# A change to a kernel

A Trainium2 kernel in Tile. Each change is traced through the code before it is run; then its result is given, and at the end why.

## The reference

~~~python
import math
import jax, jax.numpy as jnp
from jax import lax
import numpy as np
D_MODEL = 1024
BATCH = 1
SEQ = 1024
DEPTH = 1
DA_HEADS = 4
DA_HEAD_DIM = 64
DA_Q_BLOCK = 128
SW_HEADS = 8
SW_KV_HEADS = 2
SW_HEAD_DIM = 64
SW_WINDOW = 128
D_FF = 2816
CONV_WIDTH = 3
EPS = 1e-6
NEG_INF = -1e30
N_BRANCHES = 2
DA_QK_WIDTH = DA_HEADS * 2 * DA_HEAD_DIM
DA_V_WIDTH = DA_HEADS * 2 * DA_HEAD_DIM
SW_Q_WIDTH = SW_HEADS * SW_HEAD_DIM
SW_KV_WIDTH = SW_KV_HEADS * SW_HEAD_DIM
IN_SPLITS = (DA_QK_WIDTH, DA_QK_WIDTH, DA_V_WIDTH, SW_Q_WIDTH, SW_KV_WIDTH, SW_KV_WIDTH, D_MODEL, D_MODEL)
IN_COLS = 3 * DA_QK_WIDTH + SW_Q_WIDTH + 2 * SW_KV_WIDTH + N_BRANCHES * D_MODEL
kernel_name = "hybrid_diffattn_swa_sinks_convffn"
def rmsnorm(x, w):
    xf = x.astype(jnp.float32)
    y = xf * lax.rsqrt(jnp.mean(xf * xf, axis=-1, keepdims=True) + EPS)
    return (y * w.astype(jnp.float32)).astype(x.dtype)
def alibi_slopes(n_heads):
    h = jnp.arange(1, n_heads + 1, dtype=jnp.float32)
    return jnp.exp2(-8.0 * h / n_heads)
def split_cols(proj):
    idx = []
    acc = 0
    for w in IN_SPLITS[:-1]:
        acc += w
        idx.append(acc)
    return jnp.split(proj, idx, axis=-1)
def diff_attention(q, k, v, lam, lam_init, subln_w):
    B, S, _ = q.shape
    H, d = DA_HEADS, DA_HEAD_DIM
    nb = S // DA_Q_BLOCK
    q = q.reshape(B, S, H, 2, d)
    k = k.reshape(B, S, H, 2, d)
    v = v.reshape(B, S, H, 2 * d)
    slopes = alibi_slopes(H)
    qb = jnp.moveaxis(q.reshape(B, nb, DA_Q_BLOCK, H, 2, d), 1, 0)
    key_pos = jnp.arange(S)
    scale = d ** -0.5
    def block(args):
        q_blk, i = args
        s = jnp.einsum('bqhcd,bshcd->bhcqs', q_blk, k, preferred_element_type=jnp.float32) * scale
        q_pos = i * DA_Q_BLOCK + jnp.arange(DA_Q_BLOCK)
        dist = q_pos[:, None] - key_pos[None, :]
        logits = s - slopes[:, None, None, None] * dist.astype(jnp.float32)
        logits = jnp.where(dist >= 0, logits, NEG_INF)
        p = jax.nn.softmax(logits, axis=-1)
        a = p[:, :, 0] - lam * p[:, :, 1]
        return jnp.einsum('bhqs,bshe->bqhe', a.astype(v.dtype), v)
    o = lax.map(block, (qb, jnp.arange(nb)))
    o = jnp.moveaxis(o, 0, 1).reshape(B, S, H, 2 * d)
    o = rmsnorm(o, subln_w) * (1.0 - lam_init)
    return o.reshape(B, S, H * 2 * d)
def sliding_window_attention(q, k, v, sinks):
    B, S, _ = q.shape
    W, KVH, d = SW_WINDOW, SW_KV_HEADS, SW_HEAD_DIM
    G = SW_HEADS // KVH
    nb = S // W
    qb = q.reshape(B, nb, W, KVH, G, d)
    def windows(t):
        tb = t.reshape(B, nb, W, KVH, d)
        tpad = jnp.concatenate([jnp.zeros_like(tb[:, :1]), tb], axis=1)
        return jnp.concatenate([tpad[:, :-1], tpad[:, 1:]], axis=2)
    kw, vw = windows(k), windows(v)
    s = jnp.einsum('bnqkgd,bnskd->bnkgqs', qb, kw, preferred_element_type=jnp.float32) * (d ** -0.5)
    q_loc = jnp.arange(W) + W
    k_loc = jnp.arange(2 * W)
    dist = q_loc[:, None] - k_loc[None, :]
    key_abs = jnp.arange(nb)[:, None] * W + k_loc[None, :] - W
    valid = ((dist >= 0) & (dist < W))[None, :, :] & (key_abs >= 0)[:, None, :]
    slopes = alibi_slopes(SW_HEADS).reshape(KVH, G)
    logits = s - slopes[:, :, None, None] * dist.astype(jnp.float32)
    logits = jnp.where(valid[None, :, None, None], logits, NEG_INF)
    sink = jnp.broadcast_to(sinks.astype(jnp.float32).reshape(KVH, G, 1, 1), logits.shape[:-1] + (1,))
    p = jax.nn.softmax(jnp.concatenate([logits, sink], axis=-1), axis=-1)[..., :-1]
    o = jnp.einsum('bnkgqs,bnskd->bnqkgd', p.astype(v.dtype), vw)
    return o.reshape(B, S, KVH * G * d)
def conv_ffn(xn, w_up, conv_w, conv_b, w_down):
    S = xn.shape[1]
    u = xn @ w_up
    upad = jnp.pad(u, ((0, 0), (CONV_WIDTH - 1, 0), (0, 0)))
    c = conv_b
    for j in range(CONV_WIDTH):
        c = c + upad[:, j:j + S] * conv_w[j]
    gate, val = jnp.split(c, 2, axis=-1)
    return (jax.nn.silu(gate) * val) @ w_down
def setup_inputs(seed: int = 0) -> dict:
    key = jax.random.key(seed)
    ks = jax.random.split(key, 18)
    f32 = jnp.float32
    nrm = lambda k, shape, s: jax.random.normal(k, shape, f32) * s
    return {
        "x": nrm(ks[0], (BATCH, SEQ, D_MODEL), 1.0),
        "norm_mix_w": 1.0 + nrm(ks[1], (DEPTH, D_MODEL), 0.02),
        "w_in": nrm(ks[2], (DEPTH, D_MODEL, IN_COLS), D_MODEL ** -0.5),
        "lambda_q1": nrm(ks[3], (DEPTH, DA_HEAD_DIM), 0.1),
        "lambda_k1": nrm(ks[4], (DEPTH, DA_HEAD_DIM), 0.1),
        "lambda_q2": nrm(ks[5], (DEPTH, DA_HEAD_DIM), 0.1),
        "lambda_k2": nrm(ks[6], (DEPTH, DA_HEAD_DIM), 0.1),
        "subln_w": 1.0 + nrm(ks[7], (DEPTH, 2 * DA_HEAD_DIM), 0.02),
        "sinks": nrm(ks[8], (DEPTH, SW_HEADS), 0.5),
        "w_br_da": nrm(ks[9], (DEPTH, DA_V_WIDTH, D_MODEL), DA_V_WIDTH ** -0.5),
        "w_br_sw": nrm(ks[10], (DEPTH, SW_Q_WIDTH, D_MODEL), SW_Q_WIDTH ** -0.5),
        "w_mix_out": nrm(ks[11], (DEPTH, D_MODEL, D_MODEL), D_MODEL ** -0.5),
        "norm_ffn_w": 1.0 + nrm(ks[12], (DEPTH, D_MODEL), 0.02),
        "w_up": nrm(ks[13], (DEPTH, D_MODEL, 2 * D_FF), D_MODEL ** -0.5),
        "conv_w": nrm(ks[14], (DEPTH, CONV_WIDTH, 2 * D_FF), CONV_WIDTH ** -0.5),
        "conv_b": nrm(ks[15], (DEPTH, 2 * D_FF), 0.02),
        "w_down": nrm(ks[16], (DEPTH, D_FF, D_MODEL), D_FF ** -0.5),
        "norm_final_w": 1.0 + nrm(ks[17], (D_MODEL,), 0.02),
    }
def reference(x, norm_mix_w, w_in, lambda_q1, lambda_k1, lambda_q2, lambda_k2, subln_w, sinks,
              w_br_da, w_br_sw, w_mix_out, norm_ffn_w, w_up, conv_w, conv_b, w_down, norm_final_w):
    for l in range(DEPTH):
        lam_init = 0.8 - 0.6 * math.exp(-0.3 * l)
        xn = rmsnorm(x, norm_mix_w[l])
        proj = xn @ w_in[l]
        da_q, da_k, da_v, sw_q, sw_k, sw_v, g_da, g_sw = split_cols(proj)
        lam = (jnp.exp(jnp.sum(lambda_q1[l].astype(jnp.float32) * lambda_k1[l].astype(jnp.float32)))
               - jnp.exp(jnp.sum(lambda_q2[l].astype(jnp.float32) * lambda_k2[l].astype(jnp.float32)))
               + lam_init)
        y_da = diff_attention(da_q, da_k, da_v, lam, lam_init, subln_w[l])
        y_sw = sliding_window_attention(sw_q, sw_k, sw_v, sinks[l])
        merged = jax.nn.sigmoid(g_da) * (y_da @ w_br_da[l]) + jax.nn.sigmoid(g_sw) * (y_sw @ w_br_sw[l])
        x = x + merged @ w_mix_out[l]
        xn = rmsnorm(x, norm_ffn_w[l])
        x = x + conv_ffn(xn, w_up[l], conv_w[l], conv_b[l], w_down[l])
    return rmsnorm(x, norm_final_w)
_drawn_inputs = setup_inputs
def setup_inputs(seed=0):
    import zlib
    import numpy as np
    out = dict(_drawn_inputs(seed))
    spreads = {}
    factors = {'norm_mix_w': 3.219,
     'lambda_q1': 4.548,
     'lambda_k1': 3.298,
     'lambda_q2': 64.0,
     'subln_w': 6.116,
     'sinks': 32.133,
     'norm_ffn_w': 4.194,
     'conv_b': 4.136,
     'norm_final_w': 8.241}
    for name, (base, spread) in spreads.items():
        noise = np.random.default_rng([zlib.crc32(name.encode()), seed]).standard_normal(out[name].shape)
        drawn = base * np.exp(spread * noise) if base else spread * noise
        out[name] = __import__('jax').numpy.asarray(drawn.astype(out[name].dtype))
    for name, factor in factors.items():
        out[name] = (out[name] * factor).astype(out[name].dtype)
    return out
~~~

## The kernel

This version passes the check below. Parts that the changes do not touch are left out, as marked.

~~~python
import math
from contextlib import ExitStack
import numpy as np
import concourse.bass as bass
import concourse.tile as tile
from concourse import mybir
from concourse.masks import make_identity
F32 = mybir.dt.float32
F32R = mybir.dt.float32r
AF = mybir.ActivationFunctionType
ALU = mybir.AluOpType
PSUM = bass.MemoryType.PSUM
DRAM = bass.MemoryType.DRAM
P = 128
D = 1024
T = 1024
KC = D // P
NB = T // P
H2 = 512
# ... lines 20 to 25 stand in the diff
NVEC = C_LAM + 256
class Trunk:
    def __init__(self, tc, ins, out):
        self.tc, self.nc = tc, tc.nc
        (self.xT, self.w_in, self.w_br, self.w_mix, self.w_up, self.w_dn,
         self.vecs_d, self.bias_d) = ins
# ... lines 32 to 50 stand in the diff
        nc.scalar.copy(wh, raw)
        wl = self.tl(pool, [P, nk, P], "wl", F32R)
        nc.vector.tensor_tensor(wl, raw, wh.bitcast(F32), ALU.subtract)
        return wh, wl
    def mm3_both(self, ps, w, act, kcs=range(KC), late=(), o=0, between=None):
        kcs = list(kcs)
        early = [k for k in kcs if k not in late]
        for ks in (early, list(late)):
            for hf in range(2):
                if hf == 1 and ks is early and between:
                    between()
                if ks:
                    self.mm3(ps[:, hf * H2:(hf + 1) * H2], w, act, hf, ks, ks[0] == kcs[0], ks[-1] == kcs[-1], o)
    def mm3(self, ps, w, act, half, kcs=range(KC), first=True, last=True, o=0):
        nc = self.nc
        wh, wl = w
        kcs = list(kcs)
        for n, kc in enumerate(kcs):
            ah, al = act(kc, half)
            nc.tensor.matmul(ps, wh[:, kc + o, :], ah, start=first and n == 0, stop=False)
            nc.tensor.matmul(ps, wh[:, kc + o, :], al, start=False, stop=False)
            nc.tensor.matmul(ps, wl[:, kc + o, :], ah, start=False, stop=last and n == len(kcs) - 1)
    def col_sums(self, ps, sqs, n, c0):
        for b in range(n):
            for k, sq in enumerate(sqs):
                self.nc.tensor.matmul(ps[:, c0 + b:c0 + b + 1], sq[:, b * P:(b + 1) * P], self.ones,
                                      start=k == 0, stop=k == len(sqs) - 1)
    def rstd_cols(self, ssq_ps, n, width):
        nc = self.nc
        ms = self.tl(self.st, [P, 8], "ms")
        nc.vector.tensor_scalar(ms[:, :n], ssq_ps[:, :n], 1.0 / width, EPS, ALU.mult, ALU.add)
        rs = self.tl(self.st, [P, 8], "rs")
        nc.gpsimd.tensor_tensor(rs[:, :n], ms[:, :n], self.mhalf[:, :n], ALU.pow)
        return rs
    def spread(self, ps, rs, b0, n=4):
        for b in range(n):
            self.nc.tensor.transpose(ps[:, b * P:(b + 1) * P], rs[:, b0 + b:b0 + b + 1].to_broadcast([P, P]), self.ident)
    def run(self):
        nc, tc = self.nc, self.tc
        with ExitStack() as ctx:
            self.cp = ctx.enter_context(tc.tile_pool(name="cp", bufs=1))
            self.st = ctx.enter_context(tc.tile_pool(name="st", bufs=4))
            self.dp = ctx.enter_context(tc.tile_pool(name="dp", bufs=1, space=DRAM))
            self.ident = self.cp.tile([P, P], F32, name="ident")
            make_identity(nc, self.ident)
            self.ones = self.cp.tile([P, 1], F32, name="ones")
            nc.gpsimd.memset(self.ones, 1.0)
            self.mhalf = self.cp.tile([P, 8], F32, name="mhalf")
            nc.gpsimd.memset(self.mhalf, -0.5)
            self.vecs = self.cp.tile([P, NVEC], F32, name="vecs")
            warm = self.cp.tile([P, 1], F32, name="warm")
            nc.scalar.activation(warm, self.ones, AF.Exp)
# ... lines 103 to 113 stand in the diff
    def plan(self):
        unit = [[(h, "q"), (4 + h, "k"), (8 + h, "v")] for h in range(4)]
        unit += [[(12, "q"), (13, "q"), (16, "k"), (17, "v")], [(14, "q"), (15, "q")]]
        self.unit = unit
        gates = [(18 + m, "g") for m in range(16)]
        ngates = (2, 1, 2, 1, 3, 4)
        self.back = []
        order = [m for m, _ in unit[0]]
        for u in range(6):
            g = [gates.pop(0) for _ in range(ngates[u])]
            nxt = unit[u + 1] if u < 5 else []
            chunks = g[:1] + nxt + g[1:]
            order += [m for m, _ in chunks]
            self.back.append([(m, k, u + 1, hf) for m, k in chunks for hf in range(2)])
        self.back.append([(m, k, 6, hf) for m, k in gates for hf in range(2)])
# ... lines 129 to 147 stand in the diff
        with ExitStack() as ctx:
            e = ctx.enter_context
            self.xctx = ExitStack()
            self.xp = self.xctx.enter_context(tc.tile_pool(name="xp", bufs=1, side="right", reuse_waits="tile"))
            self.ap = e(tc.tile_pool(name="ap", bufs=1, side="right", reuse_waits="tile"))
            self.fpool = e(tc.tile_pool(name="fyp", bufs=1, side="right", reuse_waits="tile"))
            ap = self.gpool = self.ap
            self.xh, self.xl = {}, {}
            self.xact = lambda kc, hf: (self.xh[kc, hf], self.xl[kc, hf])
            ssq = self.tl(self.psT, [P, H2], "t")
            xr, accs = {}, []
            for hf in range(2):
                for kc in range(KC):
                    xr[kc] = self.tl(ap, [P, H2], "L", bufs=4)
                    nc.sync.dma_start(xr[kc], self.xT[kc, :, hf * H2:(hf + 1) * H2])
                    if hf == 0 and kc == 0:
                        self.wq.append(self.load_w(*self.wsrc.pop(0)))
                    wcol = self.vecs[:, C_NM + kc:C_NM + kc + 1]
                    h = self.xp.tile([P, H2], F32R, name=f"xh{kc}_{hf}")
                    nc.scalar.mul(h, xr[kc], wcol)
                    l = self.xp.tile([P, H2], F32R, name=f"xl{kc}_{hf}")
                    nc.vector.scalar_tensor_tensor(l, xr[kc], wcol, h.bitcast(F32), ALU.mult, ALU.subtract)
                    self.xh[kc, hf], self.xl[kc, hf] = h, l
                    if kc == 0:
                        acc = self.tl(ap, [P, H2], "u", bufs=9)
                        nc.scalar.activation(acc, xr[kc], AF.Square)
                    else:
                        sq = self.tl(ap, [P, H2], "u", bufs=9)
                        nc.scalar.activation(sq, xr[kc], AF.Square)
                        nc.vector.tensor_tensor(acc, acc, sq, ALU.add)
                    if hf == 0 and kc == 5:
                        self.wq.append(self.load_w(*self.wsrc.pop(0)))
                accs.append(acc)
            first = []
            for n in range(3):
                w = self.next_w()
                if n < 2:
                    ps = self.tl(self.psS, [P, T], "sc")
                    hv = [ps[:, :H2], ps[:, H2:]]
                else:
                    hv = [self.tl(self.psG, [P, H2], "g") for _ in range(2)]
                for hf in range(2):
                    self.mm3(hv[hf], w, self.xact, hf)
                    if n == 1:
                        self.col_sums(ssq, [accs[hf]], 4, hf * 4)
                if n == 1:
                    rs = self.rstd_cols(ssq, 8, D)
                if n == 2:
                    for hf in range(2):
                        ps = self.tl(self.psT, [P, H2], "t")
                        self.spread(ps, rs, hf * 4)
                        nc.vector.tensor_copy(self.rstd[:, hf * H2:(hf + 1) * H2], ps)
                first.append(hv)
            lt = self.tl(ap, [P, 64], "g", bufs=2)
            ls = self.st.tile([P, 4], F32, name="ls")
            for c in range(2):
                a = C_LAM + 128 * c
                nc.vector.tensor_tensor(lt, self.vecs[:, a:a + 64], self.vecs[:, a + 64:a + 128], ALU.mult)
                nc.vector.tensor_reduce(ls[:, c:c + 1], lt, axis=mybir.AxisListType.X, op=ALU.add)
            nc.scalar.activation(ls[:, 2:4], ls[:, 0:2], AF.Exp)
            self.neglam = self.cp.tile([P, 1], F32, name="neglam")
            nc.vector.tensor_tensor(self.neglam, ls[:, 3:4], ls[:, 2:3], ALU.subtract)
            nc.vector.tensor_scalar(self.neglam, self.neglam, LAM_INIT, None, ALU.subtract)
            self.nsink = self.cp.tile([P, 8], F32, name="nsink")
            nc.vector.tensor_scalar(self.nsink, self.vecs[:, C_SINK:C_SINK + 8], -1.0, None, ALU.mult)
            self.subw = self.cp.tile([P, 1], F32, name="subw")
            nc.vector.tensor_scalar(self.subw, self.vecs[:, C_SUB:C_SUB + 1], 1.0 - LAM_INIT, None, ALU.mult)
# ... lines 215 to 217 left out
            for n, hv in reversed(list(enumerate(first))):
# ... lines 219 to 222 left out
            def back(u, n):
                for _ in range(n):
                    if self.back[u]:
                        self.back_half(*self.back[u].pop(0), held)
            later = []
            st = None
            for u in range(6):
# ... lines 230 to 235 left out
                for i in range(NB):
# ... lines 237 to 244 left out
                    back(u, -(-len(self.back[u]) // (NB - i)))
                    self.flush(1)
                    if later:
                        later.pop(0)()
# ... lines 249 to 253 left out
            self.flush(0)
    def store(self, dst, src):
        self.stores.append((dst, src))
    def flush(self, keep):
        while len(self.stores) > keep:
            self.nc.scalar.dma_start(*self.stores.pop(0))
# ... lines 260 to 263 left out
        ps = self.tl(self.psG, [P, H2], "g")
# ... lines 265 to 332 left out
    def da_step(self, h, i, st, aT):
# ... lines 334 to 337 left out
        wp = (w + 255) // 256 * 256
        pr, rr = [], []
        for c in range(2):
            sc = self.tl(self.psS, [P, T], "sc")
# ... lines 342 to 359 left out
        for j0 in range(0, i + 1, 4):
# ... lines 361 to 364 left out
            hi, lo = aT[j0 // 4, 0], aT[j0 // 4, 1]
            nc.scalar.copy(hi[:, :nj, qo:qo + P], ps[:, :nj, :])
            nc.vector.tensor_tensor(lo[:, :nj, qo:qo + P], ps[:, :nj, :], hi[:, :nj, qo:qo + P].bitcast(F32), ALU.subtract)
    def da_av(self, h, r, aT, y):
        nc = self.nc
        vh, vl = self.vhl
        ps = self.tl(self.psT, [P, H2], "t")
        nj = 2 * r + 2
        for j in range(nj):
            hi, lo = aT[j // 4, 0][:, j % 4, :], aT[j // 4, 1][:, j % 4, :]
# ... lines 375 to 378 left out
    def da_norm(self, h, y):
        nc, ap = self.nc, self.ap
        sqs = []
        for hf in range(2):
            sqs.append(self.tl(ap, [P, H2], "sq", bufs=1))
            nc.scalar.activation(sqs[hf], y[:, hf * H2:(hf + 1) * H2], AF.Square)
            if hf == 0:
                ssq = self.tl(self.psT, [P, H2], "t")
                self.col_sums(ssq, sqs, 4, 0)
        box = []
        def sums():
            self.col_sums(ssq, sqs[1:], 4, 4)
            box.append(self.rstd_cols(ssq, 8, P))
        def half(hf):
            ps = self.tl(self.psT, [P, H2], "t")
            self.spread(ps, box[0], hf * 4)
            yy = y[:, hf * H2:(hf + 1) * H2]
            nc.vector.scalar_tensor_tensor(yy, yy, self.subw, ps, ALU.mult, ALU.mult)
            if hf == 1:
                self.store(self.yd[h], y)
        return [sums, lambda: half(0), lambda: half(1)]
    def sw_v(self, v32):
        nc = self.nc
        self.vsw = [self.tl(self.ap, [P, 4, 2, 2, 64], "v", F32R, bufs=3) for _ in range(2)]
        for n, t in enumerate(self.vsw):
            ps = self.tl(self.psT, [P, 4, 2, 64], "t")
            for b in range(4):
                nc.tensor.transpose(ps[:, b], v32[:, (4 * n + b) * P:(4 * n + b + 1) * P], self.ident)
            nc.scalar.copy(t[:, :, :, 0, :], ps)
            for g in range(2):
                nc.vector.tensor_tensor(t[:, :, g, 1, :], ps[:, :, g, :], t[:, :, g, 0, :].bitcast(F32), ALU.subtract)
    def sw_step(self, g, n, st):
        nc, ap = self.nc, self.ap
        q, k = st
        k0 = max(n - 1, 0) * P
        w = P if n == 0 else 256
        bo = T + (P if n == 0 else 0)
        sc = self.tl(self.psS, [P, 4, 256], "sc")
        s = self.tl(self.st, [P, 4, 4], "sw", bufs=4)
        L = self.tl(ap, [P, 4, 256], "L", bufs=4)
        for h in range(4):
            for part in range(2):
                nc.tensor.matmul(sc[:, h, :], q[h][:, n * P:(n + 1) * P], k[part][:, k0:k0 + 256], start=part == 0, stop=part == 1)
        for h in range(4):
            slope = 2.0 ** -(4 * g + h + 1)
            nc.vector.tensor_tensor_reduce(L[:, h, :w], sc[:, h, :w], self.bias[:, bo:bo + w], slope, 3e38, ALU.add, ALU.min, s[:, 0, h:h + 1])
        sink = self.vecs[:, C_SINK + 4 * g:C_SINK + 4 * g + 4]
        nc.vector.tensor_tensor(s[:, 0, :], s[:, 0, :], self.nsink[:, 4 * g:4 * g + 4], ALU.min)
        nc.vector.tensor_tensor(s[:, 1, :], s[:, 0, :], sink, ALU.add)
        nc.scalar.activation(s[:, 1, :], s[:, 1, :], AF.Exp)
        for h in range(4):
            nc.scalar.activation(L[:, h, :w], L[:, h, :w], AF.Exp, bias=s[:, 0, h:h + 1], scale=-1.0, accum_out=s[:, 2, h:h + 1])
        nc.vector.tensor_tensor(s[:, 2, :], s[:, 2, :], s[:, 1, :], ALU.add)
        nc.vector.reciprocal(s[:, 3, :], s[:, 2, :])
        for h in range(4):
            nc.vector.tensor_scalar(L[:, h, :w], L[:, h, :w], s[:, 3, h:h + 1], None, ALU.mult)
        po = self.tl(self.psT, [P, H2], "t")
        nblk = w // P
        parts = []
        for b in range(nblk):
            ps = self.tl(self.psT, [P, 4, P], "t")
# ... lines 440 to 442 left out
            hi, lo = pt[:, 0], pt[:, 1]
            nc.scalar.copy(hi, ps)
            nc.vector.tensor_tensor(lo, ps, hi.bitcast(F32), ALU.subtract)
            parts.append((hi, lo))
        for b, (hi, lo) in enumerate(parts):
            kb = k0 // P + b
            va = self.vsw[kb // 4][:, kb % 4, g]
            for m, pt in enumerate((hi, lo)):
                nc.tensor.matmul(po, va, pt, start=b == 0 and m == 0, stop=b == nblk - 1 and m == 1)
        t = self.tl(ap, [P, 4, P], "g", bufs=2)[0:64]
        nc.scalar.copy(t, po[64:128].rearrange("p (h q) -> p h q", h=4))
# ... lines 454 to 456 left out
        for e in range(2):
            nc.vector.tensor_tensor(y[64 * e:64 * e + 64], pv[:, :, e], tv[:, :, e], ALU.add)
        self.store(self.yd[4 + 2 * g:6 + 2 * g, :, n * P:(n + 1) * P].rearrange("c p q -> p c q"), y)
    def rest(self):
        nc, tc = self.nc, self.tc
        with ExitStack() as ctx:
            e = ctx.enter_context
            mctx = ExitStack()
            mh, ml = [], []
            with ExitStack() as bctx:
                yrp = bctx.enter_context(tc.tile_pool(name="yrp", bufs=2, reuse_waits="tile"))
                yp = bctx.enter_context(tc.tile_pool(name="yp", bufs=1, reuse_waits="tile"))
                bp = self.gpool = bctx.enter_context(tc.tile_pool(name="bp", bufs=2, reuse_waits="tile"))
                yh, yl = [], []
                for c in range(8):
                    if self.back[6]:
                        self.back_half(*self.back[6].pop(0), None)
# ... lines 474 to 477 left out
                    nc.scalar.copy(a, r)
                    nc.vector.tensor_tensor(b, r, a.bitcast(F32), ALU.subtract)
                    yh.append(a)
                    yl.append(b)
                yact = [lambda kc, hf, o=o: (yh[o + kc][:, hf * H2:(hf + 1) * H2], yl[o + kc][:, hf * H2:(hf + 1) * H2]) for o in (0, 4)]
                for b in self.back[6]:
                    self.back_half(*b, None)
                self.xctx.close()
                mp = mctx.enter_context(tc.tile_pool(name="mp", bufs=1, side="right", reuse_waits="tile"))
                for m in range(KC):
                    w = self.next_w()
                    gs = []
                    for br in range(2):
                        g = self.tl(bp, [P, T], "gr", bufs=4)
                        nc.sync.dma_start(g, self.gd[8 * br + m])
                        nc.gpsimd.tensor_tensor(g, g, self.rstd, ALU.mult)
                        nc.scalar.activation(g, g, AF.Sigmoid)
                        gs.append(g)
                    ps = self.tl(self.psS, [P, T], "sc")
                    self.mm3_both(ps, w, yact[0], range(4))
                    nc.vector.tensor_tensor(gs[0], gs[0], ps, ALU.mult)
                    for hf in range(2):
                        ps = self.tl(self.psG, [P, H2], "g")
                        self.mm3(ps, w, yact[1], hf, range(4), o=4)
                        g = gs[1][:, hf * H2:(hf + 1) * H2]
                        nc.vector.tensor_tensor(g, g, ps, ALU.mult)
                    (nc.vector if m == KC - 1 else nc.gpsimd).tensor_tensor(gs[0], gs[0], gs[1], ALU.add)
                    a = mp.tile([P, T], F32R, name=f"mh{m}")
                    b = mp.tile([P, T], F32R, name=f"ml{m}")
                    nc.scalar.copy(a, gs[0])
# ... lines 508 to 657 stand in the diff
def _cols(v):
    return np.ascontiguousarray(v.reshape(-1, P).T)
def _bias():
    p = np.arange(P, dtype=np.float32)[:, None]
    d = 896 + p - np.arange(T, dtype=np.float32)[None, :]
    da = np.where(d >= 0, d, np.float32(NEGMASK))
    d = 128 + p - np.arange(256, dtype=np.float32)[None, :]
    sw = np.where((d >= 0) & (d < 128), d, np.float32(NEGMASK))
    return np.concatenate([da, sw], 1).astype(np.float32)
def kernel(x, norm_mix_w, w_in, lambda_q1, lambda_k1, lambda_q2, lambda_k2, subln_w, sinks,
           w_br_da, w_br_sw, w_mix_out, norm_ffn_w, w_up, conv_w, conv_b, w_down, norm_final_w):
    import concourse.bacc as _bacc
# ... lines 670 to 675 left out
    cw = a(conv_w)[0].reshape(3, 2 * NF, P).transpose(2, 1, 0).reshape(P, -1)
    vecs = np.concatenate(
        [_cols(a(norm_mix_w)[0]), _cols(a(norm_ffn_w)[0]), _cols(a(norm_final_w)), _cols(a(conv_b)[0]), cw,
         a(subln_w)[0].reshape(P, 1), qs, rep(sinks), rep(lambda_q1), rep(lambda_k1), rep(lambda_q2), rep(lambda_k2)], 1)
    ins = {
        "xT": np.ascontiguousarray(a(x)[0].T).reshape(KC, P, T),
        "w_in": _chunks(a(w_in)[0]),
        "w_br": _chunks(np.concatenate([a(w_br_da)[0], a(w_br_sw)[0]], 0)),
        "w_mix": _chunks(a(w_mix_out)[0]),
        "w_up": _chunks(a(w_up)[0]),
        "w_down": _chunks(a(w_down)[0]),
        "vecs": np.ascontiguousarray(vecs),
# ... lines 688 to 691 left out
    for name, v in ins.items():
        arrays[f"in_{name}"] = v
        args.append(nc.dram_tensor(f"in_{name}", v.shape, mybir.dt.from_np(v.dtype), kind="ExternalInput").ap())
    out = nc.dram_tensor("out_T", (KC, P, T), F32, kind="ExternalOutput").ap()
# ... lines 696 to 699 left out
    return np.ascontiguousarray(got.reshape(D, T).T).reshape(1, T, D)
~~~

## The check

Each version is built for the chip and then run in the instruction-level simulator with its race detector on. The run must end, and the outputs must be finite and agree with the reference within bounds. A version can fail by a data race, a semaphore race, a deadlock, NaN or inf, wrong values, a read of memory that it has not written, or a refusal by the build. The simulator fills memory that was never written with NaN and refuses most reads of bytes that still belong to an earlier tile. Tile gives a tile its slot at its first write; tiles of one tag take their slots in the order in which the code first writes them, while other ready work may be reordered; a deadlock over slots is found when the kernel is built.

## Change 1, to the kernel above

~~~diff
--- before.py
+++ after.py
@@ -20,6 +20,8 @@
 DFF = 2816
 NF = DFF // P
 EPS = 1e-6
+RAW = 3
+DOWN = ((0, 8), (8, 15), (15, 22))
 LAM_INIT = 0.2
 NEGMASK = 1e30
 C_NM, C_NF, C_NO, C_CB, C_CW, C_SUB, C_QS, C_SINK, C_LAM = 0, 8, 16, 24, 68, 200, 201, 205, 213
@@ -32,19 +34,44 @@
         self.out = out
         self.uid = 0
         self.stores = []
+        self.uw = None
     def name(self, s):
         self.uid += 1
         return f"{s}_{self.uid}"
     def tl(self, pool, shape, tag, dt=F32, **kw):
         return pool.tile(shape, dt, tag=tag, name=self.name(tag), **kw)
     def next_w(self):
-        while len(self.wq) < 2 and self.wsrc:
+        while len(self.wq) < 2 and self.wsrc and (self.wsrc[0][1] != "pair" or self.uw or not self.wq):
             src, nk = self.wsrc.pop(0)
-            self.wq.append(self.load_w(src, nk))
+            self.wq.append(self.load_pair(src) if nk == "pair" else self.load_w(src, nk))
         return self.wq.pop(0)
+    def load_pair(self, j):
+        nc = self.nc
+        g = self.tl(self.wp, [P, 2, 4, P], "raw", bufs=RAW)
+        nc.sync.dma_start(g.rearrange("p a k c -> p (a k) c"), self.w_up[j])
+        v = self.tl(self.wp, [P, 2, 4, P], "raw", bufs=RAW) if j == 0 else self.tl(self.uw, [P, 2, 4, P], "rv", bufs=1)
+        nc.sync.dma_start(v.rearrange("p a k c -> p (a k) c"), self.w_up[j + NF])
+        sa = self.tl(self.uw, [P, 2, 4, P], "sf", bufs=2)
+        sb = self.tl(self.uw, [P, 2, 4, P], "sf", bufs=2)
+        tt = (nc.vector if j == 0 else nc.gpsimd).tensor_tensor
+        tt(sa[:, 0], v[:, 0], v[:, 1], ALU.add)
+        tt(sa[:, 1], sa[:, 0], g[:, 0], ALU.subtract)
+        tt(sb[:, 0], g[:, 0], v[:, 0], ALU.subtract)
+        tt(sb[:, 1], g[:, 1], sa[:, 1], ALU.subtract)
+        ops = {}
+        for pool, h, l, src, names in ((self.wp, "wh", "wl", g, ("A11", "A12")), (self.uw, "sh", "sl", sa, ("S1", "S2")),
+                                       (self.uw, "sh", "sl", sb, ("S3", "S4")), (self.wp, "wh", "wl", v[:, 1:2], ("A22",))):
+            n = len(names)
+            hi = self.tl(pool, [P, n, 4, P], h, F32R)
+            nc.scalar.copy(hi, src)
+            lo = self.tl(pool, [P, n, 4, P], l, F32R)
+            nc.vector.tensor_tensor(lo, src, hi.bitcast(F32), ALU.subtract)
+            for i, name in enumerate(names):
+                ops[name] = hi[:, i], lo[:, i]
+        return ops
     def load_w(self, src, nk=KC, pool=None):
         nc = self.nc
-        raw = self.tl(self.wp, [P, nk, P], "raw", bufs=3)
+        raw = self.tl(self.wp, [P, nk, P], "raw", bufs=RAW)
         nc.sync.dma_start(raw.rearrange("p (m k) c -> p m k c", m=src.shape[1]) if len(src.shape) == 4 else raw, src)
         pool = pool or self.wp
         wh = self.tl(pool, [P, nk, P], "wh", F32R)
@@ -103,11 +130,14 @@
             nc.scalar.dma_start(self.vecs, self.vecs_d)
             self.rstd = self.cp.tile([P, T], F32, name="rstd")
             self.gd = self.dp.tile([16, P, T], F32, name="gd")
+            self.x2d = self.dp.tile([8, P, T], F32, name="x2d")
+            self.hd = self.dp.tile([NF, P, T], F32, name="hd")
             self.yd = self.dp.tile([8, P, T], F32, name="yd")
             self.wp = ctx.enter_context(tc.tile_pool(name="wp", bufs=2))
-            self.psS = ctx.enter_context(tc.tile_pool(name="psS", bufs=2, space=PSUM))
-            self.psG = ctx.enter_context(tc.tile_pool(name="psG", bufs=2, space=PSUM))
-            self.psT = ctx.enter_context(tc.tile_pool(name="psT", bufs=2, space=PSUM))
+            self.pctx = ExitStack()
+            self.psS = self.pctx.enter_context(tc.tile_pool(name="psS", bufs=2, space=PSUM))
+            self.psG = self.pctx.enter_context(tc.tile_pool(name="psG", bufs=2, space=PSUM))
+            self.psT = self.pctx.enter_context(tc.tile_pool(name="psT", bufs=2, space=PSUM))
             self.plan()
             self.attention()
             self.rest()
@@ -129,19 +159,12 @@
         order += [m for m, _ in gates]
         src = [(self.w_in[m], KC) for m in order]
         src += [(self.w_br[m], KC) for m in range(KC)]
-        src += [(self.w_mix[m], KC) for m in range(KC)]
-        self.groups = [list(range(a, b)) for a, b in ((0, 4), (4, 8), (8, 12), (12, 16), (16, 18), (18, 22))]
-        dn = lambda g: [(self.w_dn[m, :, g[0]:g[0] + len(g), :], len(g)) for m in range(KC)]
-        pend = None
-        for gi, g in enumerate(self.groups):
-            for n, j in enumerate(g):
-                src.append((self.w_up[j], KC))
-                if gi < len(self.groups) - 1 and n == 0 and pend:
-                    src += dn(pend)
-                src.append((self.w_up[j + NF], KC))
-            if gi == len(self.groups) - 1:
-                src += dn(pend)
-            pend = g
+        self.mix_order = [m for k in range(4) for m in (k, k + 4)]
+        src += [(self.w_mix[m], KC) for m in self.mix_order]
+        src += [(j, "pair") for j in range(NF)]
+        self.down_order = [[(0, 0), (0, 1), (1, 0), (1, 1), (0, 2), (1, 2)] + [(m, c) for m in range(2, KC) for c in range(3)],
+                           [(m, c) for m in range(KC) for c in range(3)]]
+        src += [(self.w_dn[m, :, DOWN[c][0]:DOWN[c][1], :], DOWN[c][1] - DOWN[c][0]) for o in self.down_order for m, c in o]
         self.wsrc, self.wq = src, []
     def attention(self):
         nc, tc = self.nc, self.tc
@@ -508,150 +531,211 @@
                     nc.vector.tensor_tensor(b, gs[0], a.bitcast(F32), ALU.subtract)
                     mh.append(a)
                     ml.append(b)
-            x2p = e(tc.tile_pool(name="x2p", bufs=1, reuse_waits="tile"))
-            wctx = ExitStack()
-            fp = wctx.enter_context(tc.tile_pool(name="fp", bufs=1, reuse_waits="tile"))
-            self.x2 = []
-            fh, fl = [], []
-            with ExitStack() as bctx:
-                xtp = bctx.enter_context(tc.tile_pool(name="xtp", bufs=2, side="right", reuse_waits="tile"))
-                actx = ExitStack()
-                accp = actx.enter_context(tc.tile_pool(name="accp", bufs=1, reuse_waits="tile"))
-                acc = accp.tile([P, T], F32, name="acc")
-                mact = lambda kc, hf: (mh[kc][:, hf * H2:(hf + 1) * H2], ml[kc][:, hf * H2:(hf + 1) * H2])
-                for m in range(KC):
-                    xr = self.tl(xtp, [P, T], "xr")
-                    nc.sync.dma_start(xr, self.xT[m])
-                    w = self.next_w()
-                    ps = self.tl(self.psS, [P, T], "sc")
-                    self.mm3_both(ps, w, mact, late=(KC - 1,) if m == 0 else ())
-                    x2 = x2p.tile([P, T], F32, name=f"x2_{m}")
-                    nc.vector.tensor_tensor(x2, ps, xr, ALU.add)
-                    wcol = self.vecs[:, C_NF + m:C_NF + m + 1]
-                    a = fp.tile([P, T], F32R, name=f"fh{m}")
-                    b = fp.tile([P, T], F32R, name=f"fl{m}")
-                    nc.scalar.mul(a, x2, wcol)
-                    nc.vector.scalar_tensor_tensor(b, x2, wcol, a.bitcast(F32), ALU.mult, ALU.subtract)
-                    self.x2.append(x2)
-                    fh.append(a)
-                    fl.append(b)
-                    if m == 0:
-                        nc.scalar.activation(acc, x2, AF.Square)
-                    else:
-                        sq = self.tl(xtp, [P, T], "sq", bufs=1)
-                        nc.scalar.activation(sq, x2, AF.Square)
-                        nc.gpsimd.tensor_tensor(acc, acc, sq, ALU.add)
-            mctx.close()
-            self.fact = lambda kc, hf: (fh[kc][:, hf * H2:(hf + 1) * H2], fl[kc][:, hf * H2:(hf + 1) * H2])
-            with ExitStack() as fctx:
-                self.hp = fctx.enter_context(tc.tile_pool(name="hp", bufs=6, side="right", reuse_waits="tile"))
-                self.tp = fctx.enter_context(tc.tile_pool(name="tp", bufs=2, side="right", reuse_waits="tile"))
-                ups = [self.up_product(0)]
-                ssq = self.tl(self.psT, [P, H2], "t")
-                self.col_sums(ssq, [acc], NB, 0)
-                rs = self.rstd_cols(ssq, 8, D)
-                def spread():
+            self.mix(mh, ml, mctx)
+            self.hidden()
+            self.down()
+    def split(self, hi, lo, src):
+        self.nc.scalar.copy(hi, src)
+        self.nc.vector.tensor_tensor(lo, src, hi.bitcast(F32), ALU.subtract)
+        return hi, lo
+    def mix(self, mh, ml, mctx):
+        nc, tc = self.nc, self.tc
+        self.fctx = ExitStack()
+        xc = self.fctx.enter_context(tc.tile_pool(name="xc", bufs=1, reuse_waits="tile"))
+        self.B = {}
+        xt = {(n, k, p): xc.tile([P, H2], F32R, name=f"{n}_{k}{p}") for n in ("B11", "B21", "T1", "T3", "B22") for k in range(4) for p in "hl"}
+        acc = self.rstd
+        mact = lambda kc, hf: (mh[kc][:, hf * H2:(hf + 1) * H2], ml[kc][:, hf * H2:(hf + 1) * H2])
+        with tc.tile_pool(name="xtp", bufs=3, side="right", reuse_waits="tile") as xtp:
+            xw = {}
+            for i, m in enumerate(self.mix_order):
+                x2 = self.tl(xtp, [P, T], "x2")
+                nc.sync.dma_start(x2, self.xT[m])
+                w = self.next_w()
+                ps = self.tl(self.psS, [P, T], "sc")
+                self.mm3_both(ps, w, mact, late=(KC - 1,) if i == 0 else ())
+                self.flush(0)
+                nc.vector.tensor_tensor(x2, x2, ps, ALU.add)
+                self.store(self.x2d[m], x2)
+                xw[m] = self.tl(xtp, [P, T], "xw")
+                nc.scalar.mul(xw[m], x2, self.vecs[:, C_NF + m:C_NF + m + 1])
+                if i == 0:
+                    nc.scalar.activation(acc, x2, AF.Square)
+                else:
+                    sq = self.tl(xtp, [P, T], "sq", bufs=1)
+                    nc.scalar.activation(sq, x2, AF.Square)
+                    nc.gpsimd.tensor_tensor(acc, acc, sq, ALU.add)
+                if i % 2 == 0:
+                    continue
+                k = i // 2
+                b11, b12, b21, b22 = (xw[kc][:, hf * H2:(hf + 1) * H2] for kc in (k, k + 4) for hf in range(2))
+                for name, t in (("B11", b11), ("B21", b21), ("B22", b22)):
+                    self.B[name, k] = self.split(xt[name, k, "h"], xt[name, k, "l"], t)
+                for name, p, q in (("T1", b12, b11), ("T3", b22, b12)):
+                    t = self.tl(xtp, [P, H2], "t")
+                    nc.vector.tensor_tensor(t, p, q, ALU.subtract)
+                    self.B[name, k] = self.split(xt[name, k, "h"], xt[name, k, "l"], t)
+            self.flush(0)
+        mctx.close()
+        self.pctx.close()
+    def whole(self, pool, name, k):
+        t = self.tl(pool, [P, H2], "c", bufs=3)
+        h, l = self.B[name, k]
+        self.nc.gpsimd.tensor_tensor(t, h.bitcast(F32), l.bitcast(F32), ALU.add)
+        return t
+    def product(self, ps, a, b, ks=range(4), first=True, last=True):
+        nc = self.nc
+        ks = list(ks)
+        ah, al = a
+        for n, k in enumerate(ks):
+            bh, bl = self.B[b, k]
+            nc.tensor.matmul(ps, ah[:, k, :], bh, start=first and n == 0, stop=False)
+            nc.tensor.matmul(ps, ah[:, k, :], bl, start=False, stop=False)
+            nc.tensor.matmul(ps, al[:, k, :], bh, start=False, stop=last and n == len(ks) - 1)
+    def hidden(self):
+        nc, tc = self.nc, self.tc
+        with ExitStack() as ctx:
+            e = ctx.enter_context
+            psF = e(tc.tile_pool(name="psF", bufs=8, space=PSUM, reuse_waits="tile"))
+            self.psT = psF
+            xc2 = e(tc.tile_pool(name="xc2", bufs=1, side="right", reuse_waits="tile"))
+            self.uw = e(tc.tile_pool(name="uw", bufs=3, side="right", reuse_waits="tile"))
+            tp = e(tc.tile_pool(name="tp", bufs=2, side="right", reuse_waits="tile"))
+            prods = (("P1", "A11", "B11"), ("P2", "A12", "B21"), ("P5", "S1", "T1"), ("P7", "S3", "T3"),
+                     ("P3", "S4", "B22"), ("P6", "S2", "T2"), ("P4", "A22", "T4"))
+            for j in range(NF):
+                w = self.next_w()
+                ps = {}
+                if j == 0:
+                    for name, a, b in prods[:5]:
+                        ps[name] = self.tl(psF, [P, H2], "t")
+                        self.product(ps[name], w[a], b, range(3), last=False)
+                    for k in range(4):
+                        b22, t1, b21 = (self.whole(tp, n, k) for n in ("B22", "T1", "B21"))
+                        t2 = self.tl(tp, [P, H2], "u3" if k % 2 else "u4", bufs=1)
+                        nc.vector.tensor_tensor(t2, b22, t1, ALU.subtract)
+                        self.B["T2", k] = self.split(*(xc2.tile([P, H2], F32R, name=f"T2_{k}{p}") for p in "hl"), t2)
+                        nc.vector.tensor_tensor(t2, t2, b21, ALU.subtract)
+                        self.B["T4", k] = self.split(*(xc2.tile([P, H2], F32R, name=f"T4_{k}{p}") for p in "hl"), t2)
+                    for name, a, b in prods[:5]:
+                        self.product(ps[name], w[a], b, (3,), first=False)
+                    ssq = self.tl(psF, [P, H2], "t")
+                    self.col_sums(ssq, [self.rstd], NB, 0)
+                    rs = self.rstd_cols(ssq, 8, D)
+                    for name, a, b in prods[5:]:
+                        ps[name] = self.tl(psF, [P, H2], "t")
+                        self.product(ps[name], w[a], b)
                     for hf in range(2):
-                        ps = self.tl(self.psT, [P, H2], "t")
-                        self.spread(ps, rs, hf * 4)
-                        nc.vector.tensor_copy(self.rstd[:, hf * H2:(hf + 1) * H2], ps)
-                ups.append(self.up_product(NF, spread))
-                actx.close()
-                hs = {}
-                pend = None
-                for gi, grp in enumerate(self.groups):
-                    lastg = gi == len(self.groups) - 1
-                    for n, j in enumerate(grp):
-                        c = []
-                        for which in range(2):
-                            m = j + which * NF
-                            c.append(self.conv(m, ups.pop(0) if ups else self.up_product(m)))
-                            if pend and which == 0 and n == 0 and not lastg:
-                                self.down(pend, hs)
-                        hs[j] = self.hidden(*c)
-                    if lastg:
-                        wctx.close()
-                        self.lwp = fctx.enter_context(tc.tile_pool(name="lwp", bufs=len(grp), reuse_waits="tile"))
-                        self.last_w(grp)
-                        self.down(pend, hs)
-                    pend = grp
-                self.last(pend, hs)
-    def up_product(self, m, between=None):
-        w = self.next_w()
-        ps = self.tl(self.psS, [P, T], "sc")
-        self.mm3_both(ps, w, self.fact, late=(KC - 1,) if m == 0 else (), between=between)
-        return ps
-    def conv(self, m, ps):
-        nc, tp = self.nc, self.tp
-        us = self.tl(tp, [P, T + 2], "us")
+                        sp = self.tl(psF, [P, H2], "t")
+                        self.spread(sp, rs, hf * 4)
+                        nc.vector.tensor_copy(self.rstd[:, hf * H2:(hf + 1) * H2], sp)
+                else:
+                    for name, a, b in (prods[i] for i in (0, 1, 2, 5, 3, 4, 6)):
+                        ps[name] = self.tl(psF, [P, H2], "t")
+                        self.product(ps[name], w[a], b)
+                us = [self.tl(tp, [P, T + 2], "us", bufs=3) for _ in range(2)]
+                c11, c12, c21, c22 = (us[w][:, 2 + hf * H2:2 + (hf + 1) * H2] for w in range(2) for hf in range(2))
+                s1, u2, u3, u4 = (self.tl(tp, [P, H2], n, bufs=1) for n in ("s1", "u2", "u3", "u4"))
+                tt = nc.vector.tensor_tensor
+                nc.scalar.copy(s1, ps["P1"])
+                tt(c11, ps["P2"], s1, ALU.add)
+                tt(u2, ps["P6"], s1, ALU.add)
+                tt(u3, ps["P7"], u2, ALU.add)
+                tt(c22, ps["P5"], u3, ALU.add)
+                tt(u4, ps["P5"], u2, ALU.add)
+                tt(c12, ps["P3"], u4, ALU.add)
+                tt(c21, u3, ps["P4"], ALU.subtract)
+                c = [self.conv(j + w * NF, us[w], tp) for w in range(2)]
+                nc.scalar.activation(c[0], c[0], AF.Silu)
+                nc.vector.tensor_tensor(c[0], c[0], c[1], ALU.mult)
+                self.flush(0)
+                self.store(self.hd[j], c[0])
+            self.flush(0)
+        self.fctx.close()
+    def conv(self, m, us, tp):
+        nc = self.nc
         nc.gpsimd.memset(us[:, 0:2], 0.0)
-        nc.vector.tensor_tensor(us[:, 2:], ps, self.rstd, ALU.mult)
+        (nc.vector if m % NF == NF - 1 else nc.gpsimd).tensor_tensor(us[:, 2:], us[:, 2:], self.rstd, ALU.mult)
         c = self.tl(tp, [P, T], "c", bufs=3)
         cw = [self.vecs[:, C_CW + 3 * m + k:C_CW + 3 * m + k + 1] for k in range(3)]
         nc.scalar.activation(c, us[:, 2:], AF.Identity, bias=self.vecs[:, C_CB + m:C_CB + m + 1], scale=cw[2])
         nc.vector.scalar_tensor_tensor(c, us[:, 1:T + 1], cw[1], c, ALU.mult, ALU.add)
         nc.vector.scalar_tensor_tensor(c, us[:, 0:T], cw[0], c, ALU.mult, ALU.add)
         return c
-    def hidden(self, gate, val):
-        nc = self.nc
-        nc.scalar.activation(gate, gate, AF.Silu)
-        nc.vector.tensor_tensor(gate, gate, val, ALU.mult)
-        a = self.tl(self.hp, [P, T], "hh", F32R)
-        b = self.tl(self.hp, [P, T], "hl", F32R)
-        nc.scalar.copy(a, gate)
-        nc.vector.tensor_tensor(b, gate, a.bitcast(F32), ALU.subtract)
-        return a, b
-    def down(self, grp, hs):
-        nc = self.nc
-        act = lambda kc, hf: tuple(t[:, hf * H2:(hf + 1) * H2] for t in hs[grp[kc]])
-        for m in range(KC):
-            w = self.next_w()
-            ps = self.tl(self.psS, [P, T], "sc")
-            self.mm3_both(ps, w, act, range(len(grp)))
-            nc.vector.tensor_tensor(self.x2[m], self.x2[m], ps, ALU.add)
-    def last_w(self, grp):
-        n = len(grp)
-        r = KC // n
-        self.wlast = [self.load_w(self.w_dn[r * i:r * i + r, :, grp[0]:grp[0] + n, :].rearrange("m p k c -> p m k c"), KC, self.lwp)
-                      for i in range(n)]
-    def last(self, grp, hs):
-        nc, tp = self.nc, self.tp
-        nk = len(grp)
-        for t0, t1 in ((0, 512), (512, 768), (768, 1024)):
-            n = t1 - t0
-            acc = self.tl(tp, [P, T + 2], "us")
+    def down(self):
+        nc, tc = self.nc, self.tc
+        with ExitStack() as ctx:
+            e = ctx.enter_context
+            psD = e(tc.tile_pool(name="psD", bufs=4, space=PSUM, reuse_waits="tile"))
+            hrp = e(tc.tile_pool(name="hrp", bufs=4, reuse_waits="tile"))
+            hp = e(tc.tile_pool(name="hp", bufs=33, reuse_waits="tile"))
+            dp = e(tc.tile_pool(name="dnp", bufs=3, side="right", reuse_waits="tile"))
+            hs = {}
+            def load(hf, js):
+                for j in js:
+                    r = self.tl(hrp, [P, H2], "hr")
+                    nc.sync.dma_start(r, self.hd[j, :, hf * H2:(hf + 1) * H2])
+                    h = self.tl(hp, [P, 2, H2], "h", F32R)
+                    hs[hf, j] = self.split(h[:, 0], h[:, 1], r)
+            load(0, range(NF))
+            todo = list(range(NF))
+            tail = None
+            for hf in range(2):
+                t0, t1 = hf * H2, (hf + 1) * H2
+                acc = self.tl(dp, [P, H2], "acc", bufs=2)
+                x3s, pss = [], {}
+                for m, c in self.down_order[hf]:
+                    if c == 0:
+                        x3 = self.tl(dp, [P, H2], "x3", bufs=10)
+                        x3s.append(x3)
+                        nc.sync.dma_start(x3, self.x2d[m, :, t0:t1])
+                        pss[m] = self.tl(psD, [P, H2], "d")
+                    ps = pss[m]
+                    wh, wl = self.next_w()
+                    k0, k1 = DOWN[c]
+                    for k in range(k0, k1):
+                        ah, al = hs[hf, k]
+                        nc.tensor.matmul(ps, wh[:, k - k0, :], ah, start=k == 0, stop=False)
+                        nc.tensor.matmul(ps, wh[:, k - k0, :], al, start=False, stop=False)
+                        nc.tensor.matmul(ps, wl[:, k - k0, :], ah, start=False, stop=k == NF - 1)
+                    if hf == 0:
+                        load(1, todo[:1])
+                        todo = todo[1:]
+                    if c < 2:
+                        continue
+                    x3 = x3s[m]
+                    nc.vector.tensor_tensor(x3, x3, ps, ALU.add)
+                    if m == 0:
+                        nc.scalar.activation(acc, x3, AF.Square)
+                    else:
+                        sq = self.tl(dp, [P, H2], "sq", bufs=2)
+                        nc.scalar.activation(sq, x3, AF.Square)
+                        nc.vector.tensor_tensor(acc, acc, sq, ALU.add)
+                    nc.scalar.mul(x3, x3, self.vecs[:, C_NO + m:C_NO + m + 1])
+                    if tail:
+                        tail.pop(0)()
+                tail = self.last_norm(psD, dp, acc, x3s, t0, t1)
+            for f in tail:
+                f()
+    def last_norm(self, psD, dp, acc, x3s, t0, t1):
+        nc = self.nc
+        box = []
+        def sums():
+            ssq = self.tl(psD, [P, H2], "d")
+            self.col_sums(ssq, [acc], 4, 0)
+            box.append(self.rstd_cols(ssq, 4, D))
+        def scale():
+            ps = self.tl(psD, [P, H2], "d")
+            self.spread(ps, box[0], 0)
+            nc.scalar.copy(self.rstd[:, t0:t1], ps)
             for m in range(KC):
-                wh, wl = self.wlast[m * nk // KC]
-                ps = self.tl(self.psG, [P, H2], "g")[:, :n]
-                for k, j in enumerate(grp):
-                    o = m * nk % KC + k
-                    ah, al = (t[:, t0:t1] for t in hs[j])
-                    nc.tensor.matmul(ps, wh[:, o, :], ah, start=k == 0, stop=False)
-                    nc.tensor.matmul(ps, wh[:, o, :], al, start=False, stop=False)
-                    nc.tensor.matmul(ps, wl[:, o, :], ah, start=False, stop=k == nk - 1)
-                x3 = self.x2[m][:, t0:t1]
-                nc.vector.tensor_tensor(x3, x3, ps, ALU.add)
-                if m == 0:
-                    nc.scalar.activation(acc[:, :n], x3, AF.Square)
+                o = self.tl(dp, [P, H2], "o", bufs=6)
+                if m % 4 == 3:
+                    nc.gpsimd.tensor_tensor(o, x3s[m], self.rstd[:, t0:t1], ALU.mult)
                 else:
-                    sq = self.tl(self.lwp, [P, H2], "sq", bufs=2)
-                    nc.scalar.activation(sq[:, :n], x3, AF.Square)
-                    nc.vector.tensor_tensor(acc[:, :n], acc[:, :n], sq[:, :n], ALU.add)
-                nc.scalar.mul(x3, x3, self.vecs[:, C_NO + m:C_NO + m + 1])
-            nb = n // P
-            ssq = self.tl(self.psT, [P, H2], "t")
-            self.col_sums(ssq, [acc], nb, 0)
-            rs = self.rstd_cols(ssq, nb, D)
-            ps = self.tl(self.psT, [P, H2], "t")
-            self.spread(ps, rs, 0, nb)
-            nc.scalar.copy(self.rstd[:, t0:t1], ps[:, :n])
-            for m in range(KC):
-                o = self.tl(self.lwp, [P, H2], "o", bufs=8)
-                if m % 4 == 3:
-                    nc.gpsimd.tensor_tensor(o[:, :n], self.x2[m][:, t0:t1], self.rstd[:, t0:t1], ALU.mult)
-                else:
-                    nc.vector.tensor_tensor(o[:, :n], self.x2[m][:, t0:t1], ps[:, :n], ALU.mult)
-                nc.sync.dma_start(self.out[m, :, t0:t1], o[:, :n])
+                    nc.vector.tensor_tensor(o, x3s[m], ps, ALU.mult)
+                nc.sync.dma_start(self.out[m, :, t0:t1], o)
+        return [sums, scale]
 def _chunks(w):
     k, n = w.shape
     return np.ascontiguousarray(w.reshape(k // P, P, n // P, P).transpose(2, 1, 0, 3))
~~~

### Trace

1. Inventory. Hunk 1: `RAW = 3`, `DOWN` splits 22 hidden chunks 8/7/7. Hunk 2: `next_w` handles `"pair"` entries; `load_pair` uses tags raw, rv, sf, wh/wl, sh/sl. Hunk 3: DRAM tiles `x2d`, `hd`; PSUM pools move to `pctx`. Hunk 4: `mix_order`, 22 pairs, `down_order`. Hunk 5: `mix`, `hidden` (seven half-size products), a `conv` that works in place, `down` in two token halves, `last_norm`.

2. Is the seven-product algebra right? `load_pair` gives S1 = A21+A22, S2 = S1−A11, S3 = A11−A21, S4 = A12−S2, with g as row 1 and v as row 2. `mix` unpacks `for kc in (k, k + 4) for hf in range(2)`, so b12 is chunk k, second token half. T1 = B12−B11, T3 = B22−B12; `hidden` makes T2 = B22−T1, T4 = T2−B21. Outputs: c11 = P1+P2; u2 = P1+P6; u3 = u2+P7; c22 = u3+P5; u4 = u2+P5; c12 = u4+P3; c21 = u3−P4. Expanding c21: A11B11 + S2T2 + S3T3 − A22T4 collapses to A21B11+A22B21. The identities are Winograd's, and each sign matches.

3. Layout of `g`: `"p a k c -> p (a k) c"` puts input chunk 4a+k at `g[:, a, k]`. A11's k meets B11's chunk k, A12's k meets B21's chunk k+4. `us[0]` takes c11 and c12, `us[1]` takes c21 and c22, columns 2..513 and 514..1025; `memset(us[:, 0:2])` covers the rest. Every column `conv` reads has a writer.

4. Weight order. At the seventh mix call `wq` holds one entry, the eighth mix weight is loaded, one is popped. At the eighth, `wsrc[0][1] == "pair"`, `self.uw` is None and `wq` is not empty, so the loop stops; the pop empties it. In `hidden`, `self.uw` is set before `next_w`; pairs 0 and 1 are loaded and pair 0 is popped. At j = 21 the first down weight is loaded by `load_w`. `mix_order` and `down_order` drive both the source list and the consuming loops, so weights meet their uses.

5. Can the early pair 1 deadlock? Tag wh has two slots: pair 0 takes both (A11/A12, then A22). Pair 1's A11/A12 waits for P1 and P2 of j = 0. Those need only pair 0 and mix's B tiles. Its A22 may wait for P4, which needs T4; T4's copies and subtractions have separate tiles in `xc2` and can go ahead as ready work. Raw: g0, v0, g1 fill three; v1 goes to rv. Sf: pair 1 follows pair 0's splits. Sh: two for pair 0, one for pair 1, its second after a release. The rv slot frees after pair 1's A22 split, before pair 2 needs it. No edge returns from j = 0 to pair 1.

6. PSUM in `hidden`: j = 0 first-writes P1, P2, P5, P7, P3, ssq, P6, P4: eight banks. Does the ninth tile `sp` starve? ssq is freed by the `tensor_scalar` in `rstd_cols`, before `spread`. Even if the slot were P1's, its reader `nc.scalar.copy(s1, ps["P1"])` does not depend on `sp`. Later trips use seven of eight.

7. Split accumulation at j = 0: `range(3), last=False` starts each bank once, then `(3,), first=False` adds. Each product owns a bank, so no `first_mm` clears another's bits; the Trainium skill's PSUM page makes the whole bank the zero region. The ssq columns are each a complete one-matmul group, so bits cleared by the next start cost nothing. Each DVE instruction has one PSUM input, and GpSimd touches SBUF only.

8. `acc = self.rstd` in mix: does it clobber live gate scales? The last `g * self.rstd` precedes the Square in code on the same tile, so the write is ordered after the reads. `col_sums(ssq, [self.rstd], NB, 0)` reads the sum before the copies overwrite it, with ssq → rs → spread between. `conv` reads rstd after that.

9. Tag c is shared by `whole` (half width) and `conv` (full width), so it is sized to 4 KiB, three slots. For one k, three are live; the two subtractions free them. In the main loop c0(j) is held by its delayed store, c1(j) frees at the multiply, and c0(j+1), c1(j+1) fit; `flush(0)` then stores c0(j). Tags u3/u4 alternate safely. The final `flush(0)` stores hd[21] before the pools close.

10. Mix slots: x2 has three and its store is emitted one trip later; xw holds k and k+4 of three. x2d is stored with the unweighted x2, right for the residual. DRAM reads of `x2d` and `hd` are of tracked tiles, after all stores.

11. `down`, first half: 22 h tiles plus one second-half load per step; step 11 wants the 34th of 33 slots. It waits for `hs[0, 0]`, last read at m = 7. Do those matmuls need the blocked copy? They need weights and psD, which other ready work supplies; hr's four slots hold only second-half loads by then. Nothing closes a cycle. The 24 steps cover all 22 loads.

12. Psums in `down`: m = 0 and 1 are open together in different banks of four; start at k = 0, stop at k = 21. x3 has ten slots: eight of half 0, then m = 0, 1 of half 1. m = 2 needs a release; `tail.pop(0)()` has by then emitted sums (m = 0) and scale (m = 1). `x3s = []` rebinds, so `last_norm` keeps the old list. Acc has two slots. The last tail runs after the loop. rstd's half is written before GpSimd reads it.

13. Space, KiB: mix 28 (wp) + 80 (xc) + 34 (xtp) + 64 (mp) = 206. Hidden: 28 + 80 + 32 + 36 + 32.1 = 208.1. Down: 28 + 8 + 132 + 40 = 208. The printed cp tiles add about 6.5. Is that over the 208 usable that the Trainium skill's SBUF page gives? The passing kernel's own mix held 32 + 64 + 12 + 4 + 64 + 28 = 204 plus the same cp, so about 210.5 is already accepted; the active size is 224. The peak of the new phases, near 215, lies between those, and the reserve in this build is set in lines not shown. This stays a risk rather than a finding.

14. Pool nesting: xtp closes before `mctx`, then `pctx`; in `hidden`, tp, uw, xc2, psF close in reverse, then `fctx`. `self.uw` after closing is never used, since no pair is left. Old psS/psG uses all precede `pctx.close()`.

15. Weighing. No wrong index, missing writer, or slot cycle turned up. The riskiest new access is the wait of pair 1's wh on pair 0's products, closed by `self.product(ps[name], w[a], b, (3,), first=False)`, which needs nothing of pair 1. The remaining doubt is a refusal for space, next a slot stall in `down`. The forecast is a pass.

Verdict before the run: it passes the check (chance of passing: 82 in 100).

### Result

The version passed the check.

## Why change 1 passed

A near version gave wrong values:

~~~text
output 0 (1, 1024, 1024): relative error 1.309e+00 (under 2e-2 is asked for); farthest at (0, 119, 926): 22.832012176513672 for -28.515798568725586
~~~

From that version to this one (the hunks that bear on the fault; 8 others are left out):

~~~diff
--- before.py
+++ after.py
@@ -614,24 +615,23 @@
                         t2 = self.tl(tp, [P, H2], "u3" if k % 2 else "u4", bufs=1)
                         nc.vector.tensor_tensor(t2, b22, t1, ALU.subtract)
-                        self.B["T2", k] = self.split(xc2, xc2, t2, f"T2_{k}")
+                        self.B["T2", k] = self.split(*(xc2.tile([P, H2], F32R, name=f"T2_{k}{p}") for p in "hl"), t2)
                         nc.vector.tensor_tensor(t2, t2, b21, ALU.subtract)
-                        self.B["T4", k] = self.split(xc2, xc2, t2, f"T4_{k}")
+                        self.B["T4", k] = self.split(*(xc2.tile([P, H2], F32R, name=f"T4_{k}{p}") for p in "hl"), t2)
                     for name, a, b in prods[:5]:
                         self.product(ps[name], w[a], b, (3,), first=False)
+                    ssq = self.tl(psF, [P, H2], "t")
+                    self.col_sums(ssq, [self.rstd], NB, 0)
+                    rs = self.rstd_cols(ssq, 8, D)
                     for name, a, b in prods[5:]:
                         ps[name] = self.tl(psF, [P, H2], "t")
                         self.product(ps[name], w[a], b)
-                    ssq = self.tl(psF, [P, H2], "t")
-                    self.col_sums(ssq, [self.rstd], NB, 0)
-                    rs = self.rstd_cols(ssq, 8, D)
+                    for hf in range(2):
+                        sp = self.tl(psF, [P, H2], "t")
+                        self.spread(sp, rs, hf * 4)
+                        nc.vector.tensor_copy(self.rstd[:, hf * H2:(hf + 1) * H2], sp)
                 else:
-                    for name, a, b in prods:
+                    for name, a, b in (prods[i] for i in (0, 1, 2, 5, 3, 4, 6)):
                         ps[name] = self.tl(psF, [P, H2], "t")
                         self.product(ps[name], w[a], b)
-                        if j == 1 and name == "P1":
-                            for hf in range(2):
-                                sp = self.tl(psF, [P, H2], "t")
-                                self.spread(sp, rs, hf * 4)
-                                nc.vector.tensor_copy(self.rstd[:, hf * H2:(hf + 1) * H2], sp)
                 us = [self.tl(tp, [P, T + 2], "us", bufs=3) for _ in range(2)]
                 c11, c12, c21, c22 = (us[w][:, 2 + hf * H2:2 + (hf + 1) * H2] for w in range(2) for hf in range(2))
~~~

The easiest break is `self.rstd`, which serves two purposes. `mix` sets `acc = self.rstd` and adds the squared sums into it, so until it is overwritten it holds sums of squares. `conv` then multiplies `us[:, 2:]` by `self.rstd`, from j = 0 onward. What keeps this right is the loop inside the `if j == 0` branch, ending in `nc.vector.tensor_copy(self.rstd[:, hf * H2:(hf + 1) * H2], sp)`. It stands after `col_sums(ssq, [self.rstd], NB, 0)` and before the first `conv`.

The near version placed that loop under `if j == 1 and name == "P1"`. Both `conv` calls of j = 0 therefore came earlier in code and were scaled by the raw sums, gate and value alike. Hidden chunk 0 was finite but badly scaled and entered every output column through the down product. That fits a relative error of 1.309 with no NaN or race reported: the tile had been written and the accesses were ordered, only the contents belonged to the earlier use. The rule comes from the code: Tile keeps dependencies in written order, so a read placed before the overwrite sees the old value. That this loop alone accounts for the whole error is not run separately, but no other printed differing line shows a value fault; the 8 hunks left out cannot be read here.

On a chip. No chip run of this version is shown, and a pass in the simulator leaves that open.

The trace in hindsight. The forecast was right. Step 8 decided it: it named the double use of `self.rstd` and closed it with "`conv` reads rstd after that", which is exactly what the near version broke. Step 15 ranked pair 1's wh slot as the riskiest access instead, so the real risk was closed but not placed first.

The sums of step 13 (206, 208.1, 208, 204) recount. Step 13 rested on a space reserve in lines not shown; the result settles that the build accepts the layout. Steps 5 and 11 argued slot waits from ready work elsewhere; the pass settles that no slot deadlock arises.

To carry over. When a change lets one tile hold first an accumulator and later the scale made from it, check on the first loop trip that the overwrite stands in code after the accumulator's last read and before the first reader of the scale.
